# A change to a kernel

A Trainium2 kernel in Tile. Each change is traced through the code before it is run; then its result is given, and at the end why.

## The inputs

From the reference program:

~~~python
D_MODEL = 1024
BATCH = 1
SEQ = 1024
DEPTH = 2
CHUNK = 64
Q_BLOCK = 128
N_MIXERS = 2
N_A = (DEPTH + 1) // 2
N_B = DEPTH // 2
MLA_HEADS = 8
MLA_NOPE = 128
MLA_ROPE = 64
MLA_V = 128
MLA_Q_RANK = 384
MLA_KV_RANK = 256
MLA_IN = MLA_Q_RANK + MLA_KV_RANK + MLA_ROPE
ROPE_THETA = 10000.0
DIFF_HEADS = 8
DIFF_HEAD_DIM = 64
DIFF_V = 2 * DIFF_HEAD_DIM
DIFF_IN = 3 * DIFF_HEADS * 2 * DIFF_HEAD_DIM
D_FF = -(-8 * D_MODEL // (3 * 256)) * 256
ALPHA = (2 * DEPTH) ** 0.25
BETA = (8 * DEPTH) ** -0.25
LN_EPS = 1e-5
RMS_EPS = 1e-6
NEG_BIG = -1e30
kernel_name = "hybrid_mla_diffattn_deepnorm_encoder"
_drawn_inputs = setup_inputs
def setup_inputs(seed: int = 0) -> dict:
    key = jax.random.key(seed)
    ks = jax.random.split(key, 24)
    n = jax.random.normal
    f = jnp.float32
    d = D_MODEL
    return {
        "x": n(ks[0], (BATCH, SEQ, d), f),
        "mla_w_in": n(ks[1], (N_A, d, MLA_IN), f) * d ** -0.5,
        "mla_g_q": 1.0 + 0.02 * n(ks[2], (N_A, MLA_Q_RANK), f),
        "mla_g_kv": 1.0 + 0.02 * n(ks[3], (N_A, MLA_KV_RANK), f),
        "mla_w_uq": n(ks[4], (N_A, MLA_Q_RANK, MLA_HEADS * (MLA_NOPE + MLA_ROPE)), f) * MLA_Q_RANK ** -0.5,
        "mla_w_ukv": n(ks[5], (N_A, MLA_KV_RANK, MLA_HEADS * (MLA_NOPE + MLA_V)), f) * MLA_KV_RANK ** -0.5,
        "mla_w_o": n(ks[6], (N_A, MLA_HEADS * MLA_V, d), f) * (MLA_HEADS * MLA_V) ** -0.5 * BETA,
        "diff_w_in": n(ks[7], (N_B, d, DIFF_IN), f) * d ** -0.5,
        "diff_lam_q1": 0.1 * n(ks[8], (N_B, DIFF_HEAD_DIM), f),
        "diff_lam_k1": 0.1 * n(ks[9], (N_B, DIFF_HEAD_DIM), f),
        "diff_lam_q2": 0.1 * n(ks[10], (N_B, DIFF_HEAD_DIM), f),
        "diff_lam_k2": 0.1 * n(ks[11], (N_B, DIFF_HEAD_DIM), f),
        "diff_g_sub": 1.0 + 0.02 * n(ks[12], (N_B, DIFF_V), f),
        "diff_w_o": n(ks[13], (N_B, DIFF_HEADS * DIFF_V, d), f) * (DIFF_HEADS * DIFF_V) ** -0.5 * BETA,
        "ln_mix_g": 1.0 + 0.02 * n(ks[14], (DEPTH, d), f),
        "ln_mix_b": 0.02 * n(ks[15], (DEPTH, d), f),
        "ffn_w_gu": n(ks[16], (DEPTH, d, 2 * D_FF), f) * d ** -0.5,
        "ffn_w_down": n(ks[17], (DEPTH, D_FF, d), f) * D_FF ** -0.5 * BETA,
        "ln_ffn_g": 1.0 + 0.02 * n(ks[18], (DEPTH, d), f),
        "ln_ffn_b": 0.02 * n(ks[19], (DEPTH, d), f),
    }
def setup_inputs(seed=0):
    import zlib
    import numpy as np
    out = dict(_drawn_inputs(seed))
    spreads = {}
    factors = {'mla_g_q': 8.0, 'mla_g_kv': 8.0, 'diff_lam_k1': 8.0, 'diff_lam_q2': 8.0, 'diff_g_sub': 8.0}
    for name, (base, spread) in spreads.items():
        noise = np.random.default_rng([zlib.crc32(name.encode()), seed]).standard_normal(out[name].shape)
        drawn = base * np.exp(spread * noise) if base else spread * noise
        out[name] = __import__('jax').numpy.asarray(drawn.astype(out[name].dtype))
    for name, factor in factors.items():
        out[name] = (out[name] * factor).astype(out[name].dtype)
    return out
~~~

## The kernel

This version passes the check below. Parts that the changes do not touch are left out, as marked.

~~~python
import itertools
import math
from contextlib import ExitStack
import concourse.bass as bass
import concourse.tile as tile
from concourse import mybir
from concourse._compat import with_exitstack
F32 = mybir.dt.float32
F32R = mybir.dt.float32r
AF = mybir.ActivationFunctionType
ALU = mybir.AluOpType
PSUM = bass.MemoryType.PSUM
DRAM = bass.MemoryType.DRAM
P = 128
S = 1024
D = 1024
NTB = S // P
KD = D // P
H = 8
# ... lines 20 to 26 left out
ALPHA = 4.0 ** 0.25
# ... lines 28 to 35 left out
LAST_ORDER = (6, 7, 4, 5, 2, 3, 0, 1)
# ... lines 37 to 69 left out
):
    nc = tc.nc
    V, A, G, T = nc.vector, nc.scalar, nc.gpsimd, nc.tensor
# ... lines 73 to 79 left out
    wp = ctx.enter_context(tc.tile_pool(name="wp", bufs=3))
    big = ctx.enter_context(tc.tile_pool(name="big", bufs=5))
    ps, ps_bufs, ps_stack = None, None, None
    def banks(name, bufs):
# ... lines 84 to 87 left out
        ps = ps_stack.enter_context(tc.tile_pool(name=name, bufs=1, space=PSUM, reuse_waits="tile"))
    banks("ps0", PS_BUFS_A)
    dr = ctx.enter_context(tc.tile_pool(name="dr", bufs=1, space=DRAM))
# ... lines 91 to 94 left out
    def f32(t):
        return t.bitcast(F32)
    def big_tile(name, dt=F32R):
        return big.tile([P, 2, 1024], dt, tag="big", name=name)
    def ps_s(name):
        return ps.tile([P, 512], F32, tag="s", bufs=ps_bufs[0], name=name)
    def ps_m(name):
        return ps.tile([P, 512], F32, tag="m", bufs=ps_bufs[1], name=name)
    def ps_t(name):
# ... lines 104 to 106 left out
    def small(name, n=1):
        return sp.tile([P, 2], F32, tag="small", name=name, bufs=22)[:, :n]
    def load_w(src, cols, name, hi=None, lo=None, eng=None, raw=None, ins=False):
        if raw is None:
            raw = wp.tile([P, 1024], F32, tag="wr", bufs=2, name=f"r_{name}")
        nc.sync.dma_start(raw[:, :cols], src)
        if hi is None:
            hi = wp.tile([P, 1024], F32R, tag="wh", name=f"h_{name}")
            lo = wp.tile([P, 1024], F32R, tag="wl", name=f"l_{name}")
# ... lines 116 to 136 left out
    def layer_norm(z, sums, junk, y, g, b, name, dst, n=1):
        nmu = small(f"nmu_{name}", 2)
        V.tensor_scalar(nmu[:, 0:1], sums[:, 0:1], sums[:, 1:2], -1.0 / (32 * D), ALU.add, ALU.mult)
        V.tensor_scalar(nmu[:, 1:2], sums[:, 0:1], sums[:, 1:2], -1.0 / D, ALU.add, ALU.mult)
        ssq = small(f"ssq_{name}", 2)
        squares = [
            A.activation(
                junk[i], z[:, i * 512:(i + 1) * 512], AF.Square,
                bias=nmu[:, 0:1], scale=1.0 / 32, accum_out=ssq[:, i:i + 1],
            )
            for i in range(2)
        ]
        centred = V.scalar_tensor_tensor(y, z, nmu[:, 1:2], g, ALU.add, ALU.mult)
        ve = small(f"ve_{name}")
        V.tensor_scalar(ve, ssq[:, 0:1], ssq[:, 1:2], LN_EPS, ALU.add, ALU.add)
        rs = small(f"rs_{name}")
        scaled = G.tensor_tensor(rs, ve, mhalf[:, 0:1], ALU.pow)
        for i in range(n):
            c = slice(i * D // n, (i + 1) * D // n)
            V.scalar_tensor_tensor(y[:, c], y[:, c], rs, b[:, c], ALU.mult, ALU.add)
            nc.sync.dma_start(dst[:, c], y[:, c])
        return squares[0].ins, centred.ins, scaled.ins
# ... lines 159 to 176 left out
    def softmax_block(lp, q_pass, s_bias, i, scale, name, sm=None):
# ... lines 178 to 191 left out
        whole = sm is None
# ... lines 193 to 200 left out
    def transpose_block(ptp, pts, l, i, name):
        qc = (i % 2) * P
        for jq in range(i // 4 + 1):
# ... lines 204 to 208 left out
            for jp in range(2 * jq, 2 * jq + (nj + 1) // 2):
# ... lines 210 to 212 left out
                        ptp.tile([P, 2, 256], F32R, tag=f"pt{c}", name=f"pt{c}_{name}_{jp}") for c in "hl"
                    )
                src = pt[:, (jp % 2) * 256:(jp % 2) * 256 + n * P].rearrange("p (j q) -> p j q", j=n)
# ... lines 216 to 218 left out
    def pv_group(pts, g, v_of, name):
        po = ps_o(f"o_{name}")
        nj = 2 * g + 2
        for j in range(nj):
# ... lines 223 to 225 left out
            first, last = j == 0, j == nj - 1
# ... lines 227 to 246 left out
    def out_proj(side, w_o, o_dram, x_src, x_dst, lng, lnb, xo):
        with tc.tile_pool(name="op0", bufs=2, side=side, reuse_waits="tile") as pool:
            g = bcast_row(pool, lng, D, "mg0", "g")
            b = bcast_row(pool, lnb, D, "mb0", "b")
            wo = []
            for h in range(H):
# ... lines 253 to 262 left out
                raw = wp.tile([P, 1024], F32, tag="wr", bufs=2, name=f"r_wo0_{h}")
                nc.sync.dma_start(raw, w_o[h])
                wo.append(dst)
                if h == H - 2:
                    behind(A.copy(dst[0], raw).ins, ends["exp"])
                    behind(G.tensor_tensor(dst[1], raw, f32(dst[0]), ALU.subtract).ins, ends["norm"])
            prev = None
            for tb in LAST_ORDER:
                nm = f"a0_{tb}"
                of = pool.tile([P, H, P], F32, tag="of", name=f"of_{nm}", bufs=2)
                src = o_dram[tb // 2][:, :, (tb % 2) * P:(tb % 2) * P + P]
                nc.sync.dma_start(of, src.rearrange("h p q -> p h q"))
                ot = pool.tile([P, 2, D], F32R, tag="oh", name=f"oh_{nm}").rearrange("p a (h q) -> p a h q", h=H)
                oh, ol = ot[:, 0], ot[:, 1]
                first = tb == LAST_ORDER[0]
                for hs in (slice(0, 4), slice(4, 8)) if first else (slice(0, 8),):
                    i = A.copy(oh[:, hs], of[:, hs]).ins
                    j = V.tensor_tensor(ol[:, hs], of[:, hs], f32(oh[:, hs]), ALU.subtract).ins
                    if first:
                        behind(i, ends["pth"])
                        behind(j, ends["ptl"])
                if first:
                    behind(A.copy(wo[-1][0], raw).ins, i)
                    behind(V.tensor_tensor(wo[-1][1], raw, f32(wo[-1][0]), ALU.subtract).ins, j)
                zy = pool.tile([P, 2, D], F32, tag="zy", name=f"zy_{nm}")
                z, y = zy[:, 0], zy[:, 1]
                nc.sync.dma_start(z, x_src[tb * P:(tb + 1) * P, :])
                sums = small(f"sum_{nm}", 2)
                junk = []
                for nh in range(2):
                    c = slice(nh * 512, nh * 512 + 512)
                    m = (ps_m if nh == 0 else ps_t)(f"zp_{nm}_{nh}")
                    junk.append(m)
                    mm3(m, [(oh[:, h, :], ol[:, h, :], wo[h][0][:, c], wo[h][1][:, c]) for h in range(H)])
                    V.scalar_tensor_tensor(
                        z[:, c], z[:, c], ALPHA, m, ALU.mult, ALU.add, accum_out=sums[:, nh:nh + 1]
                    )
                if tb == LAST_ORDER[-1]:
                    y = big_tile(f"y_{nm}", F32)[:, 0]
                layer_norm(z, sums, junk, y, g, b, nm, x_dst[tb * P:(tb + 1) * P, :])
                if prev is not None:
                    raw_x(prev[1], xo, prev[0], f"a0_{prev[0]}")
# ... lines 305 to 407 stand in the diff
        c = slice((tb % 4) * P, (tb % 4) * P + P)
        pvs = []
        for kh in range(2):
            pt = ps_s(f"xTp_{name}_{kh}")
            for k in range(4):
                tr(pt[:, k * P:(k + 1) * P], y[:, (4 * kh + k) * P:(4 * kh + k + 1) * P])
            pv = pt.rearrange("p (k t) -> p k t", k=4)
            pvs.append(pv)
            if tb >= 4:
                hi, lo = (t[:, :, c] for t in xo[kh, 0])
                A.copy(hi, pv)
                V.tensor_tensor(lo, pv, f32(hi), ALU.subtract)
                A.copy(xo["r", kh, 0][:, :, c], pv)
        if tb < 4:
            b11, b12, b21, b22 = (xo["r", k, t][:, :, c] for k in range(2) for t in range(2))
            V.tensor_tensor(b12, pvs[0], b11, ALU.subtract)
            A.copy(b22, pvs[1])
            V.tensor_tensor(b11, b22, pvs[0], ALU.subtract)
            V.tensor_tensor(b21, b21, pvs[1], ALU.subtract)
            V.tensor_tensor(b21, b21, b12, ALU.add)
    def new_x(pools, name):
        xo = {}
        for kh in range(2):
            xo[kh, 0] = [
                pools[0].tile([P, 4, 512], F32R, tag=f"x{p}{kh}", name=f"x{p}{kh}_{name}", bufs=1) for p in "hl"
            ]
        for tag, pool, keys in (("ra", pools[1], ((1, 0), (1, 1))), ("rb", pools[2], ((0, 0), (0, 1)))):
            for kh, th in keys:
                xo["r", kh, th] = pool.tile([P, 4, 512], F32, tag=tag, name=f"xr{kh}{th}_{name}", bufs=2)
        return xo
    def split(dst, src, eng):
        hi, lo = dst
        A.copy(hi, src)
        return eng.tensor_tensor(lo, src, f32(hi), ALU.subtract).ins
    turns = {"op": 0}
    def op_unit(src, eng, name, tags=("wh", "wl"), pool=None):
        tag = tags[turns["op"] % len(tags)]
        turns["op"] += 1
        where = wp if tag in ("wh", "wl") else pool
        t = where.tile([P, 2, 512], F32R, tag=tag, name=f"op_{name}", bufs=6 if pool is where else 3)
        turns["last"] = split((t[:, 0], t[:, 1]), src, eng)
        return t
    def swap(side):
        return "left" if side == "right" else "right"
    def ffn(side, xo, xst, pending, layer, x_src, x_dst, lng, lnb, next_x, spare=()):
        nm = f"f{layer}"
        h_dr = [dr.tile([7, P, 4, 512], F32, name=f"h_dr{layer}_{g}") for g in range(3)]
        xst[2].close()
        st = ExitStack()
        pool = st.enter_context(tc.tile_pool(name=f"ff{layer}", bufs=1, side=side, reuse_waits="tile"))
        pool4 = st.enter_context(tc.tile_pool(name=f"ft{layer}", bufs=1, side=swap(side), reuse_waits="tile"))
# ... lines 459 to 466 left out
        def product(o, w, x, first):
            for k in range(4):
                kc = slice(k * P, (k + 1) * P)
                for a, b in ((0, 0), (0, 1), (1, 0)):
                    T.matmul(
                        o, w[:, a, kc], x[b][:, k, :], start=(first and k == 0 and (a, b) == (0, 0)),
                        stop=(k == 3 and a == 1), skip_group_check=True,
                    )
        def load(n):
            if n in r or n >= NFF:
                return
            r[n] = big_tile(f"gr{layer}_{n}", F32).rearrange("p a (b c) -> p (a b) c", b=2)
            nc.sync.dma_start(r[n], w_gu[layer, order[n]])
# ... lines 480 to 482 left out
            t = wp.tile([P, 2, 512], F32, tag="wr", name=f"gp{layer}_{n}", bufs=2)
# ... lines 484 to 487 left out
        def prepare(n, pr):
# ... lines 489 to 493 left out
            a11, a12, a21, a22 = (r[n][:, i] for i in range(4))
# ... lines 495 to 500 left out
            s3 = None
            if pr == "7":
                s3 = wp.tile([P, 2, 512], F32, tag="wr", name=f"s3_{layer}_{n}", bufs=2)[:, 0]
                V.tensor_tensor(s3, a22, a11, ALU.subtract)
            src, eng = {
# ... lines 506 to 508 left out
            eng = V if n < 2 else eng
            ops[n, pr] = op_unit(src, eng, f"g{layer}_{n}_{pr}")
        def consume(n, pr):
            w, nm_ = ops.pop((n, pr)), f"{layer}_{n}"
            if pr in "12":
# ... lines 514 to 518 left out
                p1, g0 = p1g0(n)
# ... lines 520 to 538 left out
            p1, g0 = p1g0(n)
# ... lines 540 to 546 left out
                    V.tensor_tensor(u3, u3, acc[n, "cs"][0], ALU.add)
# ... lines 548 to 585 left out
        load(0)
        load(1)
# ... lines 588 to 590 left out
        r11, r12, r21, r22 = (xo["r", k, t] for k, t in ((0, 0), (0, 1), (1, 0), (1, 1)))
        xs = {}
        for key, where in (("t2", pool), ("t1", pool), ("b22", pool), ("t3", pool), ("t4", pool4)):
            xs[key] = [
                where.tile([P, 4, 512], F32R, tag=f"{key}{p}", name=f"{key}{p}_{nm}") for p in "hl"
            ]
        def part(key, k, src, eng):
            split([t[:, k] for t in xs[key]], src[:, k], eng)
# ... lines 599 to 604 left out
        load_pre(4, V)
        for k in range(4):
            part("b22", k, r22, V)
        load_pre(5, V)
        gates(4)
        load(2)
        for u in stream[:2]:
            prepare(*u)
        for k in range(4):
            V.tensor_tensor(r22[:, k], r22[:, k], r12[:, k], ALU.subtract)
            part("t2", k, r22, V)
        for u in stream[2:ahead]:
            prepare(*u)
        for k in range(4):
            part("t3", k, r11, V)
        for k in range(4):
            part("t4", k, r21, V)
        for i, u in enumerate(stream):
# ... lines 623 to 630 stand in the diff
        st = ExitStack()
        pool = st.enter_context(tc.tile_pool(name=f"fd{layer}", bufs=1, side=side, reuse_waits="tile"))
        stx = ExitStack()
        poolh = stx.enter_context(tc.tile_pool(name=f"fh{layer}", bufs=2, side=swap(side), reuse_waits="tile"))
        poolx = stx.enter_context(tc.tile_pool(name=f"fx{layer}", bufs=1, side=swap(side), reuse_waits="tile"))
        z, sums = {}, {}
        lo_half, hi_half = slice(0, 512), slice(512, 1024)
        groups = ((0, 4), (4, 8), (8, 11))
        tags = ("wh", "o", "wl", "o")
        tt = {
            j: poolx.tile([P, 2, 512], F32, tag=f"tt{j}", name=f"tt{layer}_{j}")
            for j in (range(11) if swap(side) == "left" else reversed(range(11)))
        }
        chain, in_order, banks_read = [], [], []
        def load_down(dst, src):
            i = nc.sync.dma_start(dst, src).ins
            if in_order:
                behind(i, chain[-1])
            chain.append(i)
        def from_h(s, name, tags=tags, late=False):
            for gi, (j0, j1) in enumerate(groups):
                r = poolh.tile([P, 4, 512], F32, tag="rawh", name=f"rh{layer}_{name}_{gi}")
                load_down(r[:, :j1 - j0], h_dr[gi][s, :, :j1 - j0, :])
                for j in range(j0, j1):
                    t = op_unit(r[:, j - j0], V, f"h{layer}_{name}_{j}", tags, pool)
                    if late and j > 1:
                        behind(turns["last"], banks_read[-1])
                    yield t
        def w_block(kh, cs, name):
            for gi, (j0, j1) in enumerate(groups):
                r = big_tile(f"rw{layer}_{name}_{gi}", F32).rearrange("p a (b c) -> p (a b) c", b=2)
                src = w_dn[layer, 11 * kh + j0:11 * kh + j1, :, cs].rearrange("f p c -> p f c")
                load_down(r[:, :j1 - j0], src)
                for j in range(j0, j1):
                    yield r[:, j - j0]
        def unit(src, name, eng=G, tags=tags):
            return op_unit(src, eng, f"w{layer}_{name}", tags, pool)
# ... lines 668 to 697 left out
        def step(o, h, w, tb, first, last):
            c = slice(tb * P, (tb + 1) * P)
            for a, b_ in ((0, 0), (0, 1), (1, 0)):
                T.matmul(
                    o, h[:, a, c], w[:, b_], start=(first and (a, b_) == (0, 0)), stop=(last and a == 1),
                    skip_group_check=True,
                )
        def whole(o, hs, ws, first):
# ... lines 706 to 708 left out
        def rows(half, tb):
            return tb + 4 - 4 * half
        def added(half, cs, o, tb, acc=None, scale=1.0):
            n = rows(half, tb)
            banks_read.append(V.scalar_tensor_tensor(
                z[n][:, cs], z[n][:, cs], scale, o, ALU.mult, ALU.add,
                **({} if acc is None else {"accum_out": sums[n][:, acc:acc + 1]}),
            ).ins)
        def finish(tb, junk, y=None):
            y = z[tb] if y is None else y
            return layer_norm(z[tb], sums[tb], junk, y, g, b, f"{nm}_{tb}", x_dst[tb * P:(tb + 1) * P, :],
                              2 if next_x is None and tb == 3 else 1)
# ... lines 721 to 724 left out
        early = 3
        for tb in range(4):
            z[tb] = pool.tile([P, D], F32, tag="zd", name=f"z{layer}_{tb}", bufs=4)
        hs, ws = from_h(0, "1"), b11()
        with tc.high_priority(100):
            hs, ws = (itertools.chain([next(x) for _ in range(early)], x) for x in (hs, ws))
        x4, y4 = accumulators("x", "x"), accumulators("y", "y")
        whole(x4, hs, ws, True)
        for tb in range(4, 8):
# ... lines 734 to 737 left out
        hs = from_h(3, "5")
        hs = itertools.chain([next(hs)], hs)
        for tb in (4, 5, 6, 7, 0, 1, 2, 3):
# ... lines 741 to 765 left out
        def last(t):
            added(1, lo_half, y4[t], t, 0)
            finish(t, [y4[t], y4[t]])
        new, rest, normed = None, [], []
        if next_x is None:
            hs, ws = [], []
            for h, w in zip(from_h(2, "4", late=True), t4()):
                hs.append(h)
                ws.append(w)
                for t in range(2):
                    step(y4[t], h, w, t, False, len(hs) == 11)
            stx.close()
            last(0)
            last(1)
            for t in range(2, 4):
                for j in range(11):
                    step(y4[t], hs[j], ws[j], t, False, j == 10)
                last(t)
        else:
            gb = big_tile(f"gb_{nm}", F32)
            for i, src in enumerate((lng, lnb)):
                nc.gpsimd.dma_start(gb[:, i], src.partition_broadcast(P))
            whole(y4, from_h(2, "4", ("o",)), t4(), False)
            stx.close()
            new = next_x()
            with tc.high_priority(60):
                for t in range(4, 8):
                    to_xT(z[t], new, t, f"{nm}_{t}", (ps_s, ps_s))
            yb = [big_tile(f"y_{nm}_{i}", F32) for i in range(2)]
            junk = wp.tile([P, 2, 512], F32, tag="wr", name=f"junk_{nm}", bufs=2)
            for t in range(4):
                y = yb[t // 2][:, t % 2]
                V.scalar_tensor_tensor(
                    y[:, lo_half], z[t][:, lo_half], 1.0, y4[t], ALU.mult, ALU.add, accum_out=sums[t][:, 0:1]
                )
                A.copy(y[:, hi_half], z[t][:, hi_half])
            for t in range(4):
                y = yb[t // 2][:, t % 2]
                normed.append(layer_norm(
                    y, sums[t], [junk[:, 0], junk[:, 1]], y, gb[:, 0], gb[:, 1], f"{nm}_{t}",
                    x_dst[t * P:(t + 1) * P, :],
                ))
                rest.append(lambda t=t, y=y: to_xT(y, new, t, f"{nm}_{t}", (ps_t, ps_s)))
# ... lines 809 to 815 stand in the diff
    krp = ast.enter_context(tc.tile_pool(name="krp", bufs=1))
    lat2 = [big_tile("ck_hi"), krp.tile([P, 2, S], F32R, tag="cklo", name="ck_lo")]
    kr1, kr2 = lat2[0][:, 1], lat2[1][:, 1]
    def lat(p, k, t0, n):
        if k < 4:
            return lat4[p][t0 // 512][:, k, t0 % 512:t0 % 512 + n]
        return lat2[p][:, 0, t0:t0 + n]
    early = ast.enter_context(tc.tile_pool(name="a1e", bufs=1))
    ba, cos, sin = (early.tile([P, S], F32, tag=n, name=n) for n in ("ba", "cos", "sin"))
    with tc.tile_pool(name="a0", bufs=2, side="right") as pool:
        xs, win = {}, []
        def load_x(tb, k0=0, k1=KD):
            if tb not in xs:
                xs[tb] = [
                    pool.tile([P, D], dt, tag=tag, name=f"{tag}_{tb}", bufs=2 if tag == "x" else 3)
                    for dt, tag in ((F32, "x"), (F32R, "xh"), (F32R, "xl"))
                ]
            c = slice(k0 * P, k1 * P)
            xt, xh, xl = (t[:, c] for t in xs[tb])
            nc.sync.dma_start(xt, xt_in[tb, :, c])
            A.copy(xh, xt)
            V.tensor_tensor(xl, xt, f32(xh), ALU.subtract)
        def load_w_in(k, n=1):
            hi = pool.tile([P, 704], F32R, tag=f"wih{k}", name=f"wih{k}", bufs=1)
            lo = pool.tile([P, 704], F32R, tag=f"wil{k}", name=f"wil{k}", bufs=1)
            raw = pool.tile([P, 704], F32, tag="wraw", name=f"wraw{k}", bufs=5)
            win.append((hi, lo))
            if n == 1:
                _, j = load_w(w_in_a[k], 704, f"win{k}", hi, lo, G if k > 2 and k % 2 else V, raw, True)
                return j
            for c in (slice(0, 384), slice(384, 704)):
                nc.sync.dma_start(raw[:, c], w_in_a[k][:, c])
                A.copy(hi[:, c], raw[:, c])
                V.tensor_tensor(lo[:, c], raw[:, c], f32(hi[:, c]), ALU.subtract)
# ... lines 850 to 860 left out
        with tc.issue_after(third):
            kt = pool.tile([P, NTB, P], F32, tag="kt", name="kt", bufs=1)
# ... lines 863 to 865 left out
        def project(tbs):
            ms = [(ps_m(f"hq{tb}"), ps_t(f"hk{tb}")) for tb in tbs]
            for k in range(KD):
                kc = slice(k * P, (k + 1) * P)
                wh, wl = win[k]
# ... lines 871 to 878 left out
        def latents(tb, hq, hk):
            junk = pool.tile([P, 384], F32, tag="junk", name=f"junk{tb}")
# ... lines 881 to 899 left out
        def turn_c(tb, cn):
            hf, c, tcs = tb // 4, slice((tb % 4) * P, (tb % 4) * P + P), slice(tb * P, tb * P + P)
            for k0, nk, dst in ((0, 4, [t[hf][:, :, c] for t in lat4]), (4, 2, [t[:, :, tcs] for t in lat2])):
# ... lines 903 to 905 left out
                src = pc[:, :nk * P].rearrange("p (k t) -> p k t", k=nk)
# ... lines 907 to 917 left out
        for tb, cn in done:
            turn_c(tb, cn)
    gs, nlam = cst[:, 16:17], cst[:, 24:25]
# ... lines 921 to 924 left out
        t = wp.tile([P, 5, 64], F32, tag="wr", name="lv", bufs=2)
        for i, src in enumerate((lam_q1, lam_k1, lam_q2, lam_k2)):
# ... lines 927 to 934 left out
    with ast as st:
        pool = st.enter_context(tc.tile_pool(name="a1", bufs=2, reuse_waits="tile"))
        vp = st.enter_context(tc.tile_pool(name="a1v", bufs=12, side="right", reuse_waits="tile"))
        lp = st.enter_context(tc.tile_pool(name="a1l", bufs=4, side="right", reuse_waits="tile"))
        ptp = st.enter_context(tc.tile_pool(name="a1p", bufs=5, side="right", reuse_waits="tile"))
        for t, src in ((cos, c_cos), (sin, c_sin), (ba, c_bias_a)):
            nc.sync.dma_start(t, src)
        vt, qr, qn, kn, wts, lt, pts = {}, {}, {}, {}, {}, {}, {}
        def q_rope(pr, hf):
            if hf == 0:
                wts["p", pr] = load_w(w_a2[pr], 896, f"wa2_{pr}")
            wh, wl = wts["p", pr]
            t0 = hf * 512
            hs = slice(t0, t0 + 512)
# ... lines 949 to 965 left out
        def values(pr, tb):
            wh, wl = wts["p", pr]
# ... lines 968 to 978 left out
        def q_nope(h, hf):
            if hf == 0:
                wts["h", h] = load_w(w_a1[h], 640, f"wa1_{h}")
            wh, wl = wts["h", h]
# ... lines 983 to 991 left out
        def k_nope(h, hf):
            wh, wl = wts["h", h]
# ... lines 994 to 997 left out
            hs = slice(t0, t0 + 512)
# ... lines 999 to 1003 left out
        def score_a(h, i):
            hf, c = i // 4, slice((i % 4) * P, (i % 4) * P + P)
# ... lines 1006 to 1012 left out
            ends["norm"] = G.tensor_scalar(l[:, :n], l[:, :n], r, 1.0, ALU.mult, ALU.mult).ins
            lt[h, i] = l
        def turn_a(h, i):
            transpose_block(ptp, pts.setdefault((h, i // 2), {}), lt.pop((h, i)), i, f"a{h}_{i}")
        def mix_a(h, g):
            hc = slice((h % 2) * P, (h % 2) * P + P)
            po = pv_group(pts.pop((h, g)), g, lambda j: tuple(v[:, hc] for v in vt[h // 2, j]), f"a{h}_{g}")
            ob = vp.tile([P, 256], F32, tag="ob", name=f"ob{h}_{g}", bufs=2)
            A.copy(ob, po[:, :256])
            nc.sync.dma_start(o_dr[0][g][h], ob)
        fill = {}
        def at(slot, fn, *args):
            fill.setdefault(slot, []).append(lambda: fn(*args))
        for fn, args in ((q_rope, (0, 0)), (q_nope, (0, 0)), (k_nope, (0, 0))):
            at(-1, fn, *args)
        for slot, tbs in ((0, (0, 1)), (2, (2, 3)), (3, (4, 5)), (4, (6, 7))):
            for tb in tbs:
                at(slot, values, 0, tb)
        at(0, q_rope, 0, 1)
        at(0, q_nope, 0, 1)
        at(1, k_nope, 0, 1)
        for h in range(1, H):
            b = 8 * (h - 1)
            if h % 2 == 0:
                at(b + 2, q_rope, h // 2, 0)
                for slot, tb in ((3, 0), (4, 1), (6, 2), (7, 3), (8, 4), (8, 5), (9, 6), (11, 7)):
                    at(b + slot, values, h // 2, tb)
                at(b + 7, q_rope, h // 2, 1)
            at(b + 1, q_nope, h, 0)
# ... lines 1042 to 1047 stand in the diff
    def x_pools(name, side):
        stacks = [ExitStack() for _ in range(3)]
        pools = [
            x.enter_context(tc.tile_pool(name=f"{n}{name}", bufs=1, side=side, reuse_waits="tile"))
            for x, n in zip(stacks, ("xo", "xa", "xb"))
        ]
        return new_x(pools, name), stacks + [pools[1]]
    xst, wts = ExitStack(), {}
    def next_x():
        pool = xst.enter_context(tc.tile_pool(name="xp0", bufs=1, side="right", reuse_waits="tile"))
        wts["v", 0] = [load_w(w_b_v[0, kh], 1024, f"wbv0_{kh}") for kh in range(2)]
# ... lines 1059 to 1072 stand in the diff
        lp = st.enter_context(tc.tile_pool(name="b1l", bufs=5, reuse_waits="tile"))
        pool = st.enter_context(tc.tile_pool(name="b1", bufs=2, reuse_waits="tile"))
        ptp = st.enter_context(tc.tile_pool(name="b1p", bufs=4, reuse_waits="tile"))
        bb = pool.tile([P, S], F32, tag="bb", name="bb", bufs=1)
        nc.sync.dma_start(bb, c_bias_b)
        vt, lt, pts, sqs, q_slot = {}, {}, {}, {}, {}
        qt = [big_tile(f"bq{j}") for j in range(2)]
        kt = [big_tile(f"bk{j}") for j in range(2)]
        ob = big_tile("bo", F32)
        q_hi = [qt[0][:, 0], qt[0][:, 1], qt[1][:, 0]]
        q_lo = [qt[1][:, 1]] + [pool.tile([P, S], F32R, tag=f"ql{j}", name=f"ql{j}", bufs=1) for j in range(2)]
        for ql in q_lo:
            for mp in range(2):
                b = slice(64 - mp * 64, 128 - mp * 64)
                z = bb[b, :512]
                i = G.tensor_tensor(ql[b, mp * 512:mp * 512 + 512], z, z, ALU.subtract).ins
                behind(i, normed[-1][2])
        def values_b(pr, tb):
# ... lines 1091 to 1093 left out
            hf, c = tb // 4, slice((tb % 4) * P, (tb % 4) * P + P)
            m = ps_m(f"bv{pr}_{tb}")
# ... lines 1096 to 1103 left out
            i = A.copy(vh, m[:, :256])
            j = V.tensor_tensor(vl, m[:, :256], f32(vh), ALU.subtract)
            vt[pr, tb] = (vh, vl)
            return i.ins, j.ins
        def proj_b(h, which, hf):
            if (which, h) not in wts:
                wts[which, h] = load_w(w_b_qk[h, which], 1024, f"wb{h}_{which}")
            wh, wl = wts[which, h]
            hs = slice(hf * 512, hf * 512 + 512)
# ... lines 1113 to 1160 left out
        def last_rows(tb):
# ... lines 1162 to 1168 left out
        def norm_b2(h, g0=0, g1=4):
            parts = []
# ... lines 1171 to 1179 left out
            if h < H - 2:
                for g in range(g0, g1):
                    nc.sync.dma_start(o_dr[1][g][h], o_rows(h, g))
        fill = {}
        def at(slot, fn, *args):
            fill.setdefault(slot, []).append(lambda: fn(*args))
        def table():
            tc.keep_in_program_order(A.add_instruction(mybir.InstLoadActFuncSet(
                name=nc.get_next_instruction_name(), act_func_set_id=6, engine=mybir.EngineType.Activation)))
        def first_values():
            for tb in range(4, 8):
                out_of_banks = values_b(0, tb)
                if tb < 7:
                    for i, j in zip(normed[tb - 3], out_of_banks):
                        behind(i, j)
        at(-1, first_values)
        at(-1, rest[0])
        at(-1, proj_b, 0, 0, 1)
        for tb in range(4):
            for fn in rest[tb + 1:tb + 2]:
                at(-1, fn)
            at(-1, values_b, 0, tb)
        at(-1, proj_b, 0, 0, 0)
        at(-1, proj_b, 0, 1, 0)
        at(-1, proj_b, 0, 1, 1)
        at(-1, table)
        for h in range(1, H):
            b = 8 * (h - 1)
            for j, slot in enumerate((2, 3, 5, 6) if h < H - 1 else (1, 2, 3, 5)):
                at(b + slot, proj_b, h, j // 2, j % 2 if h < H - 1 else 1 - j % 2)
            if h % 2 == 0:
                for slot, tb in ((1, 0), (3, 1), (6, 2), (7, 3), (8, 4), (9, 5), (10, 6), (13, 7)):
                    at(b + slot, values_b, h // 2, tb)
        for h in range(H - 1):
            at(8 * h + 9, norm_b, h)
            at(8 * h + 10, norm_b2, h)
        at(8 * H - 6, norm_b, H - 1, 3, 4)
# ... lines 1217 to 1234 stand in the diff
    xo, stacks = x_pools("m1", "left")
    pending = proj[0].rest(ln_mix_g[1], ln_mix_b[1], xo)
    banks("ps4", PS_BUFS)
    ffn("right", xo, stacks, pending, 1, xs_dr[2], out, ln_ffn_g[1], ln_ffn_b[1], None)
    ps_stack.close()
def kernel(**inputs):
    import numpy as np
    import concourse.bacc as bacc
    from concourse.bass_utils import run_bass_kernel_spmd
    a = {k: np.asarray(v) for k, v in inputs.items()}
    f = np.float32
    def cc(v):
        return np.ascontiguousarray(v)
    w_uq = a["mla_w_uq"][0].reshape(NQ, P, H, 192)
    w_ukv = a["mla_w_ukv"][0].reshape(NKV, P, H, 256)
    w_a1 = np.concatenate(
        [
            w_uq[..., :128].transpose(2, 1, 0, 3).reshape(H, P, NQ * P),
# ... lines 1253 to 1269 left out
    c_cos = np.concatenate([cos.T] * 4, axis=0)
    c_sin = np.concatenate([sin.T, -sin.T] * 2, axis=0)
# ... lines 1272 to 1308 left out
    dram, args = {}, []
    for name, v in arrays.items():
        v = cc(v)
        dram[f"in_{name}"] = v
        args.append(nc.dram_tensor(f"in_{name}", v.shape, mybir.dt.from_np(v.dtype), kind="ExternalInput").ap())
    args.append(nc.dram_tensor("out_0_dram", (S, D), F32, kind="ExternalOutput").ap())
# ... lines 1315 to 1318 left out
~~~

## The check

Each version is built for the chip and then run in the instruction-level simulator with its race detector on. The run must end, and the outputs must be finite and agree with the reference within bounds. A version can fail by a data race, a semaphore race, a deadlock, NaN or inf, wrong values, a read of memory that it has not written, or a refusal by the build. The simulator fills memory that was never written with NaN and refuses most reads of bytes that still belong to an earlier tile. Tile gives a tile its slot at its first write; tiles of one tag take their slots in the order in which the code first writes them, while other ready work may be reordered; a deadlock over slots is found when the kernel is built.

## Change 1, to the kernel above

~~~diff
--- before.py
+++ after.py
@@ -305,103 +305,145 @@
                 prev = (tb, y)
         return lambda: raw_x(prev[1], xo, prev[0], f"a0_{prev[0]}")
     class OutProj:
-        HEADS = H - 2
-        def __init__(self, side, w_dr, o_dram, o_here, x_src, x_dst, scale):
+        ROWS = (2, 3, 0, 1)
+        def __init__(self, side, w_dr, o_dram, raws, whole, here, x_src, x_dst):
             self.st = ExitStack()
-            self.pool = self.st.enter_context(tc.tile_pool(name="op1", bufs=2, side=side, reuse_waits="tile"))
-            self.o_dram, self.o_here, self.x_src, self.x_dst, self.scale = o_dram, o_here, x_src, x_dst, scale
-            self.oh, self.z, self.sums, self.m = {}, {}, {}, {}
-            for tb in LAST_ORDER[:2]:
-                self.of(tb)
-            self.wo = []
-            for h in range(H):
-                if h < self.HEADS:
-                    t = self.pool.tile([P, 2, D], F32, tag=f"wo{h}", name=f"wo1_{h}", bufs=1)
-                    nc.sync.dma_start(t, w_dr[h])
-                    t = t.bitcast(F32R)
-                    self.wo.append((t[:, 0], t[:, 1]))
-                else:
-                    t = [wp.tile([P, D], F32, tag=f"w{p}", name=f"w{p}o1_{h}") for p in "hl"]
-                    for p in range(2):
-                        nc.sync.dma_start(t[p], w_dr[h][:, p])
-                    self.wo.append([x.bitcast(F32R) for x in t])
-        def of(self, tb):
-            nm, n = f"a1_{tb}", self.HEADS
-            k = LAST_ORDER.index(tb)
-            first = k < 2
-            of = (wp if k < 4 else self.pool).tile(
-                [P, H, P], F32, tag="wr" if k < 4 else f"z{LAST_ORDER[k % 2]}", name=f"of_{nm}", bufs=2 if k < 4 else 1,
-            )[:, :n]
-            src = self.o_dram[tb // 2][:n, :, (tb % 2) * P:(tb % 2) * P + P]
-            nc.sync.dma_start(of, src.rearrange("h p q -> p h q"))
-            if tb == LAST_ORDER[0]:
-                hl = [wp.tile([P, D], F32R, tag=f"w{p}", name=f"o{p}_{nm}") for p in "hl"]
+            self.pool = self.st.enter_context(tc.tile_pool(name="op1", bufs=1, side=side, reuse_waits="tile"))
+            self.w_dr, self.o_dram, self.raws, self.x_src, self.x_dst = w_dr, o_dram, raws, x_src, x_dst
+            self.whole, self.here = whole, here
+            self.w, self.a, self.z, self.sums, self.junk, self.turn = {}, {}, {}, {}, {}, 0
+            self.p1, self.p17 = [
+                [t[:, i] for t in (wp.tile([P, 2, 512], F32, tag=f"w{j}", name=f"p{n}{j}_o1") for j in "hl")
+                 for i in range(2)]
+                for n in ("1", "17")
+            ]
+        def ring(self, name):
+            return self.pool.tile([P, 2, 512], F32R, tag="op", name=f"oo{name}", bufs=12)
+        def weights(self, p):
+            for k in range(4):
+                t = self.w[p, k] = self.ring(f"w{p}_{k}")
+                nc.sync.dma_start(f32(t), self.w_dr[p][k])
+        def load(self, t, h):
+            for g in range(4):
+                nc.sync.dma_start(t[:, g * 256:(g + 1) * 256], self.o_dram[g][h])
+            return t
+        def raw(self, h):
+            self.turn += 1
+            t = self.load(self.raws[self.turn % 2], h)
+            return t[:, :512], t[:, 512:]
+        def upper(self, k):
+            t = self.whole[k] if k < 2 else self.here[:, k % 2]
+            return t[:, :512], t[:, 512:]
+        def operand(self, p, k, src, eng):
+            t = self.a[p, k] = self.ring(f"a{p}_{k}")
+            split((t[:, 0], t[:, 1]), src, eng)
+        def scratch(self, name):
+            t = wp.tile([P, 2, 512], F32, tag="wr", name=f"s{name}", bufs=2)
+            return t[:, 0], t[:, 1]
+        def low_heads(self):
+            self.weights("1")
+            self.weights("7")
+            for k in range(4):
+                a11, a21 = self.raw(k)
+                self.operand("1", k, a11, V)
+                s3, _ = self.scratch(f"o3_{k}")
+                G.tensor_tensor(s3, a11, a21, ALU.subtract)
+                self.operand("7", k, s3, G)
+        def high_rows(self, k):
+            a11, a21 = self.raw(k)
+            s2, s1 = self.scratch(f"o1_{k}")
+            G.tensor_tensor(s1, a21, self.upper(k)[1], ALU.add)
+            G.tensor_tensor(s2, s1, a11, ALU.subtract)
+            self.operand("6", k, s2, V)
+            self.operand("5", k, s1, V)
+        def low_rows(self, k):
+            a11, a21 = self.raw(k)
+            a12, a22 = self.upper(k)
+            s4, s1 = self.scratch(f"o4_{k}")
+            G.tensor_tensor(s1, a21, a22, ALU.add)
+            G.tensor_tensor(s1, a11, s1, ALU.subtract)
+            G.tensor_tensor(s4, s1, a12, ALU.add)
+            self.operand("3", k, s4, V)
+        def product(self, p, i, bank):
+            m = bank(f"zp_a1_{p}_{i}")
+            for k in range(4):
+                a, w = self.a[p, k], self.w[p, k]
+                for x, y in ((0, 0), (0, 1), (1, 0)):
+                    T.matmul(m, a[:, x, i * P:(i + 1) * P], w[:, y], start=(k == 0 and x == y), stop=(k == 3 and x == 1))
+            return m
+        def first(self, i):
+            A.copy(self.p1[i], self.product("1", i, ps_m))
+        def seventh(self, i):
+            V.tensor_tensor(self.p17[i], self.p1[i], self.product("7", i, ps_m), ALU.add)
+        def rows(self, tb, z):
+            self.z[tb], self.sums[tb] = z, small(f"sum_a1_{tb}", 2)
+            nc.sync.dma_start(z, self.x_src[tb * P:(tb + 1) * P, :])
+        def based(self, tb):
+            z, p = self.z[tb], (self.p1 if tb < 4 else self.p17)[tb % 4]
+            A.activation(z, z, AF.Copy, scale=ALPHA)
+            for nh in range(2):
+                c = slice(nh * 512, nh * 512 + 512)
+                G.tensor_tensor(z[:, c], z[:, c], p, ALU.add)
+        def added(self, tb, nh, m, last=False):
+            z, c = self.z[tb], slice(nh * 512, nh * 512 + 512)
+            if last:
+                V.scalar_tensor_tensor(
+                    z[:, c], z[:, c], 1.0, m, ALU.mult, ALU.add, accum_out=self.sums[tb][:, nh:nh + 1]
+                )
             else:
-                if first:
-                    t = self.pool.tile([P, 2, D], F32R, tag="oh", name=f"oh_{nm}", bufs=1)
-                else:
-                    t = big_tile(f"oh_{nm}")
-                hl = [t[:, p] for p in range(2)]
-            self.oh[tb] = [t.rearrange("p (h q) -> p h q", h=H) for t in hl]
-            if first:
-                self.z[tb] = self.pool.tile([P, D], F32, tag=f"z{tb}", name=f"z_{nm}", bufs=1)
-            elif k % 2 == 0:
-                self.pair = big_tile(f"z_{nm}", F32)
-            if not first:
-                self.z[tb] = self.pair[:, k % 2]
-            nc.sync.dma_start(self.z[tb], self.x_src[tb * P:(tb + 1) * P, :])
-            self.sums[tb] = small(f"sum_{nm}", 2)
-            self.split(tb, slice(0, n), of)
-        def split(self, tb, hs, o):
-            oh, ol = (t[:, hs] for t in self.oh[tb])
-            A.activation(oh, o, AF.Copy, scale=self.scale)
-            V.scalar_tensor_tensor(ol, o, self.scale, f32(oh), ALU.mult, ALU.subtract)
-        def product(self, tb, nh, heads, stop):
-            if (tb, nh) not in self.m:
-                where = ps_t if (nh and tb not in LAST_ORDER[:2]) or (tb, heads[0]) == (LAST_ORDER[1], self.HEADS) else ps_m
-                self.m[tb, nh] = where(f"zp_a1_{tb}_{nh}_{heads[0]}")
-            m, c = self.m[tb, nh], slice(nh * 512, nh * 512 + 512)
-            oh, ol = self.oh[tb]
-            start = heads[0] in (0, self.HEADS) and not (heads[0] and tb not in LAST_ORDER[:2])
-            for h in heads:
-                for a, w in ((oh, 0), (oh, 1), (ol, 0)):
-                    T.matmul(
-                        m, a[:, h, :], self.wo[h][w][:, c], start=(start and h == heads[0] and a is oh and w == 0),
-                        stop=(stop and h == heads[-1] and a is ol), skip_group_check=True,
-                    )
-        def added(self, tb, nh, scale, last):
-            z, c = self.z[tb], slice(nh * 512, nh * 512 + 512)
-            kw = {"accum_out": self.sums[tb][:, nh:nh + 1]} if last else {}
-            V.scalar_tensor_tensor(z[:, c], z[:, c], scale, self.m[tb, nh], ALU.mult, ALU.add, **kw)
-        def early(self, tb, heads):
-            for nh in range(2):
-                self.product(tb, nh, heads, heads[-1] == self.HEADS - 1)
-            if heads[-1] == self.HEADS - 1:
+                V.tensor_tensor(z[:, c], z[:, c], m, ALU.add)
+        def low_z(self):
+            for i in self.ROWS:
+                self.rows(i, self.pool.tile([P, D], F32, tag=f"z{i}", name=f"z_a1_{i}"))
+        def rest(self, lng, lnb, xo):
+            gb = [wp.tile([P, D], F32, tag=f"w{j}", name=f"g{j}_a1") for j in "hl"]
+            for t, src in zip(gb, (lng, lnb)):
+                nc.gpsimd.dma_start(t, src.partition_broadcast(P))
+            def finish(tb, m):
+                z = self.z[tb]
+                layer_norm(z, self.sums[tb], [m, m], z, *gb, f"a1_{tb}", self.x_dst[tb * P:(tb + 1) * P, :])
+            for j in range(2):
+                t = big_tile(f"z_a1_{j}", F32)
+                for i in range(2):
+                    self.rows(4 + self.ROWS[2 * j + i], t[:, i])
+            for i in self.ROWS:
+                self.based(4 + i)
+            for i in self.ROWS:
+                self.based(i)
+            for i in self.ROWS:
+                m = self.product("6", i, ps_m)
+                self.added(i, 1, m)
                 for nh in range(2):
-                    self.added(tb, nh, ALPHA, False)
-                    del self.m[tb, nh]
-        def late(self, tb):
-            self.split(tb, slice(self.HEADS, H), self.o_here(tb))
-            first = tb in LAST_ORDER[:2]
-            for nh in range(2):
-                self.product(tb, nh, range(self.HEADS if first else 0, H), True)
-                self.added(tb, nh, 1.0 if first else ALPHA, True)
-        def rest(self, lng, lnb, xo):
-            gb = big_tile("gb1", F32)
-            for i, src in enumerate((lng, lnb)):
-                nc.gpsimd.dma_start(gb[:, i], src.partition_broadcast(P))
+                    self.added(4 + i, nh, m)
+            self.weights("4")
+            for k in range(4):
+                self.operand("4", k, self.upper(k)[1], V)
+            for i in self.ROWS:
+                m = self.product("5", i, ps_t)
+                self.added(i, 1, m)
+                self.added(4 + i, 1, m, True)
+            self.weights("2")
+            for k in range(4):
+                self.operand("2", k, self.upper(k)[0], V)
+            for i in self.ROWS:
+                m = self.product("4", i, ps_m)
+                self.added(4 + i, 0, m, True)
+                finish(4 + i, m)
+            self.weights("3")
+            for k in range(4):
+                self.low_rows(k)
             prev = None
-            for tb in LAST_ORDER:
-                if tb not in LAST_ORDER[:2]:
-                    self.of(tb)
-                if tb != LAST_ORDER[0]:
-                    self.late(tb)
-                z = self.z[tb]
-                layer_norm(z, self.sums[tb], [self.m[tb, nh] for nh in range(2)], z, gb[:, 0], gb[:, 1],
-                           f"a1_{tb}", self.x_dst[tb * P:(tb + 1) * P, :])
+            for i in self.ROWS:
+                m = self.product("2", i, ps_t)
+                self.added(i, 0, m, True)
+                raw_x(self.z[4 + i], xo, 4 + i, f"a1_{4 + i}")
+            for i in self.ROWS:
+                m = self.product("3", i, ps_m)
+                self.added(i, 1, m, True)
+                finish(i, m)
                 if prev is not None:
                     raw_x(self.z[prev], xo, prev, f"a1_{prev}")
-                prev = tb
+                prev = i
             self.st.close()
             return lambda: raw_x(self.z[prev], xo, prev, f"a1_{prev}")
     def raw_x(y, xo, tb, name):
@@ -623,8 +665,8 @@
             if i + ahead < len(stream):
                 prepare(*stream[i + ahead])
             consume(*u)
-            if i % 5 == 0 and 40 <= i < 40 + 5 * len(spare):
-                spare[i // 5 - 8]()
+            if i % 3 == 0 and 39 <= i < 39 + 3 * len(spare):
+                spare[i // 3 - 13]()
         st.close()
         for i in (1, 0):
             xst[i].close()
@@ -809,7 +851,8 @@
         st.close()
         return new, rest, normed
     o_dr = [[dr.tile([H, P, 256], F32, name=f"o_dr{l}_{g}") for g in range(4)] for l in range(2)]
-    wo_dr = [dr.tile([P, 2, D], F32, name=f"wo_dr{h}") for h in range(H)]
+    wo_dr = {p: dr.tile([4, P, 2, 512], F32, name=f"wo_dr{p}") for p in "1763542"}
+    wt_dr = [dr.tile([P, 4, 512], F32, name=f"wt_dr{k}") for k in range(4)]
     xs_dr = [dr.tile([S, D], F32, name=f"xs_dr{l}") for l in range(3)]
     lat4 = [[big_tile(f"c{p}{hf}").rearrange("p a (b t) -> p (a b) t", b=2) for hf in range(2)] for p in range(2)]
     ast = ExitStack()
@@ -1042,6 +1085,27 @@
             at(b + 2, k_nope, h, 0)
             at(b + (6 if h < H - 1 else 4), q_nope, h, 1)
             at(b + (7 if h < H - 1 else 5), k_nope, h, 1)
+        parts, raw_t = [(k, q) for k in range(4) for q in range(4)], {}
+        def take(i):
+            k, q = parts[i]
+            raw_t[i] = pool.tile([P, 4, P], F32, tag="ws", name=f"ws{i}", bufs=3)
+            for j in range(2):
+                src = w_o_b[k + 4 * j].rearrange("p (b c) -> p b c", b=2)[:, :, q * P:(q + 1) * P]
+                nc.sync.dma_start(raw_t[i][:, 2 * j:2 * j + 2], src)
+        def combine(i):
+            t = raw_t[i]
+            tc.keep_in_program_order(G.tensor_tensor(t[:, 0], t[:, 1], t[:, 0], ALU.subtract))
+            G.tensor_tensor(t[:, 1], t[:, 3], t[:, 1], ALU.subtract)
+            G.tensor_tensor(t[:, 3], t[:, 3], t[:, 0], ALU.subtract)
+            G.tensor_tensor(t[:, 2], t[:, 2], t[:, 3], ALU.subtract)
+        def put(i):
+            k, q = parts[i]
+            nc.sync.dma_start(wt_dr[k][:, :, q * P:(q + 1) * P], raw_t.pop(i))
+        for i in range(len(parts)):
+            slot = 16 + 2 * i
+            at(slot, take, i)
+            at(slot + 1, combine, i)
+            at(slot + 2, put, i)
         at(12, constants)
         attention(score_a, turn_a, mix_a, fill, 2, (0, 0))
     banks("ps2", PS_BUFS)
@@ -1059,14 +1123,23 @@
         return new_xT(pool, "f0")
     xo, stacks = x_pools("m0", "right")
     pending = out_proj("left", w_o_a, o_dr[0], x, xs_dr[0], ln_mix_g[0], ln_mix_b[0], xo)
-    def split_wo(h, c):
-        cs = slice(c * 512, c * 512 + 512)
-        raw = wp.tile([P, 1024], F32, tag="wr", name=f"pwo{h}_{c}", bufs=2)[:, :512]
-        nc.sync.dma_start(raw, w_o_b[h][:, cs])
-        nc.sync.dma_start(wo_dr[h][:, :, cs], f32(op_unit(raw, V, f"pwo{h}_{c}")))
+    def split_wo(p, k):
+        raw = wp.tile([P, 2, 512], F32, tag="wr", name=f"pwo{p}_{k}", bufs=2)[:, 0]
+        if p in "123"[:2]:
+            src = w_o_b[k + 4 * "12".index(p)][:, :512]
+        elif p == "3":
+            src = w_o_b[k + 4][:, 512:]
+        else:
+            src = wt_dr[k][:, "5746".index(p)]
+        nc.sync.dma_start(raw, src)
+        t = wp.tile([P, 2, 512], F32R, tag=("wh", "wl")[turns["op"] % 2], name=f"op_pwo{p}_{k}")
+        turns["op"] += 1
+        A.activation(t[:, 0], raw, AF.Copy, scale=gs)
+        V.scalar_tensor_tensor(t[:, 1], raw, gs, f32(t[:, 0]), ALU.mult, ALU.subtract)
+        nc.sync.dma_start(wo_dr[p][k], f32(t))
     xT, rest, normed = ffn(
         "left", xo, stacks, pending, 0, xs_dr[0], xs_dr[1], ln_ffn_g[0], ln_ffn_b[0], next_x,
-        [lambda h=h, c=c: split_wo(h, c) for h in range(H) for c in range(2)],
+        [lambda p=p, k=k: split_wo(p, k) for p in "1763542" for k in range(4)],
     )
     banks("ps3", PS_BUFS_B)
     with ExitStack() as st:
@@ -1217,18 +1290,31 @@
         at(8 * H - 5, norm_b2, H - 1, 3, 4)
         at(8 * H - 4, norm_b, H - 1, 2, 3)
         at(8 * H - 3, norm_b2, H - 1, 2, 3)
-        first, second = LAST_ORDER[:2]
         proj = []
         def begin_out():
             xst.close()
-            proj.append(OutProj("right", wo_dr, o_dr[1], last_rows, xs_dr[1], xs_dr[2], gs))
+            whole = [f32(kt[0][:, i]) for i in range(2)]
+            proj.append(OutProj(
+                "right", wo_dr, o_dr[1], [f32(q_hi[1]), f32(q_lo[1])], whole, ob, xs_dr[1], xs_dr[2],
+            ))
+            proj[0].low_heads()
+        def out_part(name, *a):
+            return lambda: getattr(proj[0], name)(*a)
+        def whole_heads():
+            for i in range(2):
+                proj[0].load(proj[0].whole[i], 4 + i)
         b = 8 * (H - 1) - 2
         at(b, begin_out)
-        for slot, what, args in (
-            (3, "early", (first, (0, 1))), (4, "early", (first, (2, 3))), (5, "early", (first, (4, 5))),
-            (8, "early", (second, tuple(range(H - 2)))), (9, "late", (first,)),
-        ):
-            at(b + slot, lambda what, *a: getattr(proj[0], what)(*a), what, *args)
+        at(b + 2, whole_heads)
+        at(b + 3, lambda: proj[0].low_z())
+        for j, i in enumerate(OutProj.ROWS):
+            at(b + 3 + j // 2, out_part("first", i))
+            at(b + 5 + j // 2, out_part("seventh", i))
+        at(b + 6, out_part("weights", "6"))
+        for k in range(3):
+            at(b + 6 + k // 2, out_part("high_rows", k))
+        at(b + 7, out_part("high_rows", 3))
+        at(b + 7, out_part("weights", "5"))
         attention(score_b, turn_b, mix_b, fill, 2, (0, 60))
         norm_b(H - 1, 0, 2)
         norm_b2(H - 1, 0, 2)
~~~

### Trace

1. Hunks in order.
 - `OutProj` becomes seven products: ring tag `op` (12 slots), `p1`/`p17` in `wh`/`wl`, scratch in `wr`, banks `m` and `t`, `z0..z3`.
 - The `ffn` spare rule goes from every fifth to every third unit.
 - `wo_dr` becomes seven DRAM tiles `[4, P, 2, 512]`, and `wt_dr` appears, `[P, 4, 512]` times 4.
 - Attention A gains `take`/`combine`/`put` with tag `ws`, 3 slots, on SP and GpSimd.
 - `split_wo` now scales weights by `gs`.
 - Attention B schedules `begin_out`, `whole_heads`, `low_z`, `first`, `seventh`, `high_rows` and `weights`.

2. Is the algebra right? After `combine`, plane 0 is B12-B11, plane 1 is B22-B12, plane 3 is B22-B12+B11, plane 2 is B21 minus plane 3. `"5746".index(p)` picks planes 0, 1, 2, 3 for products 5, 7, 4, 6. The operands are S1 = A21+A22, S2 = S1-A11, S3 = A11-A21, and `low_rows` gives A12+A11-S1 = A12-S2. Rows 0..3 receive P1+P2 left and P1+P6+P5+P3 right. Rows 4..7 receive P1+P7+P6+P4' left, where P4' is A22 times the negated T4, and P1+P7+P6+P5 right. These are the four blocks of the product. `gs` sat on the value dimension of `oh`, which is the weights' partition dimension, so scaling weights is equal.

3. Do the row sums come out once per half? For high rows, half 1 takes `True` at product 5 and half 0 at product 4. For low rows, half 0 takes it at product 2 and half 1 at product 3. Each is that half's last addition.

4. The spare rule: i = 39 gives index 0, i = 78 gives 13, i = 120 gives 27; 28 lambdas are passed. Whether `stream` reaches 121 units stands in left-out lines.

5. `ws`: i = 0 uses slots 16, 17, 18; i = 7 uses 30, 31, 32; i = 15 uses 46, 47, 48. In slot 32, `put(7)` is listed before `take(8)`, so in code order at most one tile need be live against 3 slots. The operands of `combine` are SBUF fp32 on GpSimd, which is legal. The shapes `[P, 2, 128]` and `[P, 4, 128]` match their DRAM sides.

6. Are heads 4 and 5 in DRAM before `whole_heads`? It runs at slot 56; `norm_b2(5)` stores at slot 50. Head 6 comes from `norm_b2` at slot 58, head 7 group 3 at 59 and group 2 at 61. `high_rows(2)` and `high_rows(3)` run at 61, registered after that `norm_b2`, so the upper rows are written first. Which head last uses `q_hi[1]`, `q_lo[1]` and `kt[0]` is in left-out lines.

7. PSUM groups in `product`: start only at k = 0 with (0, 0), stop at k = 3 with (1, 0), 12 matmuls, 512 fp32 columns in one bank. The Trainium skill's PSUM page has a start clear the written bits of a whole bank and quadrants; each bank here carries one group, so that clear harms nothing.

8. `wh`/`wl`: three slots each. `p1` takes one of each, `p17` one, `gb` the third. The last head's projection weights are read by slot 53, while `first` writes at 57. `gb` is written after them and fits.

9. Now ring tag `op`, `bufs=12`. Does `low_heads`, at slot 54, fit? First writes in code order:
 - `self.weights("1")`: w1_0..w1_3, slots 1-4 of the ring.
 - `self.weights("7")`: w7_0..w7_3, slots 5-8.
 - k = 0: a1_0, a7_0, slots 9, 10.
 - k = 1: a1_1, a7_1, slots 11, 12.
 - k = 2: a1_2 is the thirteenth tile, a7_2 the fourteenth.
 - k = 3: a1_3 the fifteenth, a7_3 the sixteenth.
 So a1_2 needs one release, and a1_3 needs three in all.

10. Who can release a tile before that? The readers of w1_k and a1_k are `first(2)`, `first(3)`, `first(0)`, `first(1)`; those of w7_k and a7_k are the four `seventh` calls. Each `product` loops k = 0..3, so no group can stop before a1_3 exists. w1_0 is free only after all four groups have run their k = 0 matmuls.

11. Can reordering save it? The k = 0 matmuls of rows 2, 3, 0 and 1 could be issued ahead, releasing w1_0 and a1_0; then k = 1 would release two more, enough for a1_2, a7_2, a1_3 and a7_3. But each row opens its own `ps_m` tile, and that bank is released only by `A.copy(self.p1[i], ...)`, which follows the group's k = 3. All four groups would have to stand open in four `m` banks at once. With fewer, row 0 waits for a bank held by row 2, row 2 waits for a1_3, a1_3 waits for w1_0, and w1_0 waits for row 0.

12. How many `m` banks exist? `PS_BUFS_B` is left out. PSUM has 8 banks, shared by tags `s`, `m`, `t` and `o` during attention B, where scores, transposes and value products all need theirs. Nothing printed requires four for `m`: the removed code held at most two halves of one row block at a time. Even four would demand that the scheduler interleave four groups by k. The closing line is therefore missing, and the cycle stands on the likely counts.

13. Could the `7` products drain instead? They need a7_3, the sixteenth tile, and `seventh` is later still. No release comes from there.

14. The later ring use, briefly: w6 (4), a6 and a5 (8) make 12, then w5 waits for product 6, which needs only those 12 and can run. w4 and a4 follow releases of products 6 and 5. Only the first fill overcommits. The pool size is 12*4 KiB + 4*4 KiB = 64 KiB; the removed one was 6*8 + 8 + 2*4 = 64 KiB, so this is not a space refusal.

15. Weighing: the arithmetic, shapes and DRAM order hold on the printed lines. The spare count and the reused q/k buffers remain unseen. The ring needs 15 tiles before its first product can finish and has 12; that wait should be found while the kernel is built, before any value is computed. The forecast is a deadlock over slots.

Verdict before the run: it deadlocks (chance of passing: 13 in 100).

### Result

The version deadlocked.

~~~text
DeadlockException: Deadlock detected!
Tile zp_a1_1_0_15518 (needed by I-15519, InstMatmult from kernel.py::372) is waiting for a slot of tag 'm' of pool 'ps3' (bufs=2); all of that tag's slots are held by zp_a1_1_2_15414, zp_a1_1_3_15428.
Tile ooa1_2_15197 (needed by I-15198, InstTensorCopy from kernel.py::482) is waiting for a slot of tag 'op' of pool 'op1' (bufs=12); all of that tag's slots are held by ooa1_0_15173, ooa1_1_15185, ooa7_0_15178, ooa7_1_15190, oow1_0_15153, oow1_1_15155, oow1_2_15157, oow1_3_15159, oow7_0_15161, oow7_1_15163, oow7_2_15165, oow7_3_15167.
Tile so1_0_15705 (needed by I-15706, InstTensorTensor from kernel.py::355) is waiting for a slot of tag 'wr' of pool 'wp' (bufs=2); all of that tag's slots are held by so3_2_15200, so3_3_15212.
If the tiles on a line above must be live at the same time, raise bufs= for their tag or give some of them another tag.
  line 1401, in kernel: with tile.TileContext(nc, schedule_with_timeline_sim=True) as tc:
~~~

## Trying a fix

Steps 9 to 12 found this: the first line's tag `m`, `bufs=2`, rules out four open groups; the second's tag `op`, `bufs=12`, blocks `ooa1_2` with four `oow7` tiles held; the third's `wr` wait follows. Product 1 needs its eight tiles first; moving `self.weights("7")` down costs no space.

~~~diff
--- before.py
+++ after.py
@@ -343,5 +343,4 @@
         def low_heads(self):
             self.weights("1")
-            self.weights("7")
             for k in range(4):
                 a11, a21 = self.raw(k)
@@ -350,4 +349,5 @@
                 G.tensor_tensor(s3, a11, a21, ALU.subtract)
                 self.operand("7", k, s3, G)
+            self.weights("7")
         def high_rows(self, k):
             a11, a21 = self.raw(k)
~~~

Weights 1 and both operand sets make exactly 12 tiles, so each `first` group can finish with two `m` banks and release eight slots; weights 7 then take four. Later fills also peak at 12, and the `wr` scratch drains. No space is added. The main risk is a hidden second fault: `low_rows` still uses `q_lo[1]`, and the returned lambda reads `z1`, both after their pools close. Chance of passing: 66 in 100.

The patched version passed the check.

The pass confirms that the reordered fill ends the slot deadlock and that both pool-close risks in the forecast cause no failure under the check; the patched version was not run on a chip. The patch cures the fault for the check with `bufs=12` and all seven products kept. It gives up loading product 7's weights before product 1 has released ring slots. The printed code shows no second place to mend.

## Why change 1 failed

The deciding rule is stated with the check: tiles of one tag are first written in code order, so a tile that waits for a slot also holds back every later tile of its tag. Before the change, the output projection had no such ring: in its pool each weight tile had its own tag, `wo0` to `wo5`, with `bufs=1`, so those weights could not take slots that activation operands needed.

On a chip. The build stops while the instructions are being ordered, so no program exists and nothing reaches a chip.

The trace in hindsight. Steps 9 to 11 decided it, with the order of the ring's first writes and the banks held by unfinished rows. Sixteen tiles in the first fill, a1_3 as the fifteenth, and 64 KiB for both the old and the new pool hold on a recount.

Step 12 rested on the left-out `PS_BUFS_B`, expecting fewer than four `m` banks; the message settles it at two. Steps 4 and 6 left the length of `stream` and the last use of the q/k buffers open. The failure settled neither, but the patched version changes neither and passes, so under the check neither was a fault. Step 14's account of the later ring use, with the weights of product 7 now written last in the first fill, is borne out by the same pass: no later fill deadlocks.

To carry over. When several multi-operand products share one ring tag, list its first writes in code order and check that each product's last operand arrives within `bufs`, counting as held every tile that the unfinished product or a later one still reads. Then check whether enough PSUM banks exist for the product's groups to release anything early.
